# Views and addressing of the activation-side sums for the two-by-two fast product in the down projection

A Trainium2 kernel in raw Bass, reviewed for correctness before it was run.

## The reference

~~~python
import jax, jax.numpy as jnp
from jax import lax
import numpy as np
D_MODEL = 2048
BATCH = 1
SEQ = 256
DEPTH = 1
HEAD_DIM = 128
N_SB_HEADS = 8
N_DSA_HEADS = 8
N_IDX_HEADS = 16
IDX_DIM = 64
ROPE_THETA = 500000.0
ROPE_DIM = HEAD_DIM // 4
IDX_ROPE_DIM = IDX_DIM // 4
MAX_TOPK = 256
D_FF = 5632
CONV_WIDTH = 3
Q_BLOCK = 128
EPS = 1e-6
SB_W = N_SB_HEADS * HEAD_DIM
DSA_W = N_DSA_HEADS * HEAD_DIM
IDX_QW = N_IDX_HEADS * IDX_DIM
IN_SPLITS = (SB_W, SB_W, SB_W, DSA_W, DSA_W, DSA_W, IDX_QW, IDX_DIM, N_IDX_HEADS, D_MODEL, D_MODEL)
IN_COLS = sum(IN_SPLITS)
IN_OFFSETS = tuple(int(v) for v in np.cumsum(IN_SPLITS)[:-1])
kernel_name = "hybrid_stickbreak_dsa_convffn"
def rms_norm(x, g):
    xf = x.astype(jnp.float32)
    y = xf * lax.rsqrt(jnp.mean(xf * xf, axis=-1, keepdims=True) + EPS)
    return (y * g.astype(jnp.float32)).astype(x.dtype)
def partial_rope(x, positions, rot_dim):
    half = rot_dim // 2
    freqs = ROPE_THETA ** (-jnp.arange(0, rot_dim, 2, dtype=jnp.float32) / rot_dim)
    ang = positions.astype(jnp.float32)[..., None] * freqs
    cos = jnp.cos(ang)[:, :, None, :].astype(x.dtype)
    sin = jnp.sin(ang)[:, :, None, :].astype(x.dtype)
    x1, x2, rest = x[..., :half], x[..., half:rot_dim], x[..., rot_dim:]
    return jnp.concatenate([x1 * cos - x2 * sin, x1 * sin + x2 * cos, rest], axis=-1)
def to_blocks(a):
    b, s = a.shape[:2]
    return a.reshape(b, s // Q_BLOCK, Q_BLOCK, *a.shape[2:]).swapaxes(0, 1)
def from_blocks(a):
    nb, b, qb = a.shape[:3]
    return a.swapaxes(0, 1).reshape(b, nb * qb, *a.shape[3:])
def stick_breaking_attention(q, k, v):
    S = q.shape[1]
    scale = HEAD_DIM ** -0.5
    key_pos = jnp.arange(S)
    starts = jnp.arange(S // Q_BLOCK, dtype=jnp.int32) * Q_BLOCK
    def block(args):
        qb, start = args
        z = jnp.einsum('bqhd,bshd->bhqs', qb, k).astype(jnp.float32) * scale
        t = start + jnp.arange(Q_BLOCK)
        mask = key_pos[None, :] < t[:, None]
        log_beta = jax.nn.log_sigmoid(z)
        log_1mb = jnp.where(mask, jax.nn.log_sigmoid(-z), 0.0)
        suffix = lax.cumsum(log_1mb, axis=3, reverse=True) - log_1mb
        a = jnp.where(mask, jnp.exp(log_beta + suffix), 0.0)
        return jnp.einsum('bhqs,bshd->bqhd', a.astype(v.dtype), v)
    out = lax.map(block, (to_blocks(q), starts))
    return from_blocks(out)
def indexed_sparse_attention(q, k, v, iq, ik, iw, topk):
    B, S = q.shape[:2]
    scale = HEAD_DIM ** -0.5
    idx_scale = IDX_DIM ** -0.5 * N_IDX_HEADS ** -0.5
    key_pos = jnp.arange(S)
    bidx = jnp.arange(B)[:, None, None]
    starts = jnp.arange(S // Q_BLOCK, dtype=jnp.int32) * Q_BLOCK
    def block(args):
        qb, iqb, iwb, start = args
        t = start + jnp.arange(Q_BLOCK)
        sc = jnp.einsum('bqhd,bsd->bqhs', iqb, ik).astype(jnp.float32)
        score = jnp.einsum('bqhs,bqh->bqs', jax.nn.relu(sc), iwb.astype(jnp.float32) * idx_scale)
        causal = key_pos[None, :] <= t[:, None]
        score = jnp.where(causal[None], score, -jnp.inf)
        _, sel = lax.top_k(score, topk)
        valid = sel <= t[None, :, None]
        k_sel = k[bidx, sel]
        v_sel = v[bidx, sel]
        logits = jnp.einsum('bqhd,bqkhd->bhqk', qb, k_sel).astype(jnp.float32) * scale
        logits = jnp.where(valid[:, None], logits, -jnp.inf)
        p = jax.nn.softmax(logits, axis=-1)
        return jnp.einsum('bhqk,bqkhd->bqhd', p.astype(v.dtype), v_sel)
    out = lax.map(block, (to_blocks(q), to_blocks(iq), to_blocks(iw), starts))
    return from_blocks(out)
def causal_depthwise_conv(u, w, b):
    C = u.shape[-1]
    y = lax.conv_general_dilated(u, w[:, None, :].astype(u.dtype), window_strides=(1,),
                                 padding=[(CONV_WIDTH - 1, 0)],
                                 dimension_numbers=('NWC', 'WIO', 'NWC'),
                                 feature_group_count=C)
    return y + b
def setup_inputs(seed: int = 0) -> dict:
    key = jax.random.key(seed)
    ks = jax.random.split(key, 13)
    f32 = jnp.float32
    x = jax.random.normal(ks[0], (BATCH, SEQ, D_MODEL), f32)
    positions = jnp.broadcast_to(jnp.arange(SEQ, dtype=jnp.int32), (BATCH, SEQ))
    attn_norm_g = 1.0 + 0.02 * jax.random.normal(ks[1], (D_MODEL,), f32)
    w_in = jax.random.normal(ks[2], (D_MODEL, IN_COLS), f32) * D_MODEL ** -0.5
    q_norm_g = 1.0 + 0.02 * jax.random.normal(ks[3], (HEAD_DIM,), f32)
    k_norm_g = 1.0 + 0.02 * jax.random.normal(ks[4], (HEAD_DIM,), f32)
    w_branch = jax.random.normal(ks[5], (SB_W + DSA_W, D_MODEL), f32) * SB_W ** -0.5
    w_out = jax.random.normal(ks[6], (D_MODEL, D_MODEL), f32) * D_MODEL ** -0.5
    ffn_norm_g = 1.0 + 0.02 * jax.random.normal(ks[7], (D_MODEL,), f32)
    w_up = jax.random.normal(ks[8], (D_MODEL, 2 * D_FF), f32) * D_MODEL ** -0.5
    conv_w = jax.random.normal(ks[9], (CONV_WIDTH, 2 * D_FF), f32) * CONV_WIDTH ** -0.5
    conv_b = 0.01 * jax.random.normal(ks[10], (2 * D_FF,), f32)
    w_down = jax.random.normal(ks[11], (D_FF, D_MODEL), f32) * D_FF ** -0.5
    return {"x": x, "positions": positions, "attn_norm_g": attn_norm_g, "w_in": w_in,
            "q_norm_g": q_norm_g, "k_norm_g": k_norm_g, "w_branch": w_branch, "w_out": w_out,
            "ffn_norm_g": ffn_norm_g, "w_up": w_up, "conv_w": conv_w, "conv_b": conv_b,
            "w_down": w_down}
def reference(x, positions, attn_norm_g, w_in, q_norm_g, k_norm_g, w_branch, w_out,
              ffn_norm_g, w_up, conv_w, conv_b, w_down):
    B, S, _ = x.shape
    topk = min(MAX_TOPK, S // 4)
    for _layer in range(DEPTH):
        h = rms_norm(x, attn_norm_g)
        proj = h @ w_in
        (q_sb, k_sb, v_sb, q_ds, k_ds, v_ds, q_ix, k_ix, w_ix, g_sb, g_ds) = jnp.split(proj, IN_OFFSETS, axis=-1)
        heads = lambda a, n, d: a.reshape(B, S, n, d)
        o_sb = stick_breaking_attention(heads(q_sb, N_SB_HEADS, HEAD_DIM),
                                        heads(k_sb, N_SB_HEADS, HEAD_DIM),
                                        heads(v_sb, N_SB_HEADS, HEAD_DIM)).reshape(B, S, SB_W)
        qd = partial_rope(rms_norm(heads(q_ds, N_DSA_HEADS, HEAD_DIM), q_norm_g), positions, ROPE_DIM)
        kd = partial_rope(rms_norm(heads(k_ds, N_DSA_HEADS, HEAD_DIM), k_norm_g), positions, ROPE_DIM)
        vd = heads(v_ds, N_DSA_HEADS, HEAD_DIM)
        iq = partial_rope(heads(q_ix, N_IDX_HEADS, IDX_DIM), positions, IDX_ROPE_DIM)
        ik = partial_rope(k_ix[:, :, None, :], positions, IDX_ROPE_DIM)[:, :, 0, :]
        o_ds = indexed_sparse_attention(qd, kd, vd, iq, ik, w_ix, topk).reshape(B, S, DSA_W)
        merged = (jax.nn.sigmoid(g_sb) * (o_sb @ w_branch[:SB_W])
                  + jax.nn.sigmoid(g_ds) * (o_ds @ w_branch[SB_W:]))
        x = x + merged @ w_out
        h = rms_norm(x, ffn_norm_g)
        u = causal_depthwise_conv(h @ w_up, conv_w, conv_b)
        gate, val = jnp.split(u, 2, axis=-1)
        x = x + (jax.nn.silu(gate) * val) @ w_down
    return x
_drawn_inputs = setup_inputs
def setup_inputs(seed=0):
    import zlib
    import numpy as np
    out = dict(_drawn_inputs(seed))
    spreads = {}
    factors = {'attn_norm_g': 3.152, 'q_norm_g': 8.0, 'k_norm_g': 8.0, 'ffn_norm_g': 3.947, 'conv_b': 8.0}
    for name, (base, spread) in spreads.items():
        noise = np.random.default_rng([zlib.crc32(name.encode()), seed]).standard_normal(out[name].shape)
        drawn = base * np.exp(spread * noise) if base else spread * noise
        out[name] = __import__('jax').numpy.asarray(drawn.astype(out[name].dtype))
    for name, factor in factors.items():
        out[name] = (out[name] * factor).astype(out[name].dtype)
    return out
~~~

## The kernel before

This version read memory that it had not written, or went out of bounds:

~~~text
RuntimeError: Attempt to read data for sbuf tensor ffP_206 (id: 164) accessed memory that's potentially conflicting with
  - ffT_55 (line 99, 
~~~

Parts that the change does not touch are left out, as marked.

~~~python
import math
from collections import namedtuple
import numpy as np
import concourse.bass as bass
from concourse import mybir
from contextlib import ExitStack
def hybrid_layer(nc, x, positions, attn_norm_g, w_in, q_norm_g, k_norm_g, w_branch, w_out,
                 ffn_norm_g, w_up, conv_w, conv_b, w_down, out):
    f32 = mybir.dt.float32
    f32r = mybir.dt.float32r
    i32 = mybir.dt.int32
    ACT = mybir.ActivationFunctionType
    ALU = mybir.AluOpType
    AX = mybir.AxisListType
    ds = bass.ds
    P = 128
    S, D = x.shape[1], x.shape[2]
    TH = S // P
    KT = D // P
    HD = 128
    NH = 8
    NI, ID = 16, 64
    FF = w_down.shape[0]
    FT = FF // P
    TOPK = min(256, S // 4)
    EPS = 1e-6
    SCALE = HD ** -0.5
    IDX_SCALE = ID ** -0.5 * NI ** -0.5
    HALF = HD // 4 // 2
    IHALF = ID // 4 // 2
    GRP = 512
    CK = 2
    CPG = KT // CK
    BLOCK = 2 * GRP
    SLOTS = 4
    AHEAD = 3
    NB = 5
    TAIL_AT = 7 * BLOCK
    TAIL = ID + NI
    TAIL_CK = 4
    GATE_AT = TAIL_AT + TAIL
    KEYS = P + S
    C_ROWS = KT // TAIL_CK
    C_HEADS = C_ROWS + NB * 2 * CPG
    C_GATES = C_HEADS + 4 * CPG
    C_BRANCH = C_GATES + 8 * CPG
    C_OUT = C_BRANCH + 4 * CPG
    C_UP = C_OUT + 4 * CPG
    NU = FF // GRP
    C_DOWN = C_UP + NU * 2 * CPG
    PAIRS = FT // 2
    BATCHES = [(6, 2, 3), (8, 2, 7), (10, 2, 11), (12, 1, 15), (0, 2, 26), (2, 1, 30)]
    SUMMED = [k + j for k, n, _ in BATCHES for j in range(n)]
    Step = namedtuple("Step", "m pair made chunk raw")
    def down_steps():
        first = [(0, k, None) for k in range(6)]
        rest = [k for k in range(13, PAIRS)]
        for i in range(7):
            first += [(0, SUMMED[i], i), (0, rest[i], None)]
        first += [(0, k, None) for k in rest[7:]]
        rest = [k for k in range(PAIRS) if k not in SUMMED]
        second = [(1, rest[0], None)]
        for i in range(10):
            second += [(1, SUMMED[i], i), (1, rest[i + 1], None)]
        second += [(1, rest[11], None)]
        table, chunk = [], C_DOWN
        for i, (m, pair, made) in enumerate(first + second):
            table.append(Step(m, pair, made, chunk, C_DOWN + 2 * i))
            chunk += 2 if made is None else 4
        assert all(sorted(s.pair for s in table if s.m == m) == [*range(PAIRS)] for m in range(2))
        return table, chunk
    STEPS, C_END = down_steps()
    S_LIST = [s for s in STEPS if s.made is not None]
    S_COUNT = {s: i for i, s in enumerate(S_LIST)}
    S_LAST = [[s for s in S_LIST if s.m == m][-1] for m in range(2)]
    P_END = [STEPS[PAIRS].chunk, C_END]
    ORDER = [["11p1", "12v5", "22v5", "u2", "u3", "11p2", "12v3", "21q4", "22e8", "12u2", "21u3",
# ... lines 78 to 80 left out
    def summed(m, name):
        return len(ORDER[0]) * m + ORDER[m].index(name) + 1
    for first in (C_ROWS, C_HEADS, C_GATES, C_BRANCH, C_OUT, C_UP, C_DOWN):
        assert first % SLOTS == 0
    NONCAUSAL, TAKEN, MASKED = -1e38, -3e38, -1e30
    ROUND = 1.5 * 2.0 ** 23
    TWO_PI_A, TWO_PI_B = 6.28125, 0.00193500518798828125
    TWO_PI_C = 2 * math.pi - TWO_PI_A - TWO_PI_B
    SIN_MAX = 3.1415925
    FREQS = [float(np.float32(500000.0) ** np.float32(-i / HALF)) for i in range(HALF)]
    ctx = ExitStack()
    with ctx:
        KB = 1024
        ARENA = 206 * KB
        arena = ctx.enter_context(nc.sbuf_tensor("arena", [P, ARENA // 4], f32))
        base = nc.lookup_mloc(arena).addr
        def at(name, shape, offset, dtype=f32):
            assert offset + 4 * int(np.prod(shape)) <= ARENA
            return nc.alloc_sbuf_tensor_at(name, [P, *shape], dtype, offset=base + offset)
        def sem(name):
            return ctx.enter_context(nc.semaphore(name))
# ... lines 102 to 106 left out
        y = at("y", [TH, D], 88 * KB)
        ffT = at("ffT", [FT, 2 * S], 0, f32r)
        qkT = at("qkT", [2 * NH, 2 * S], 104 * KB)
        oT = at("oT", [2 * NH, 2 * S], 104 * KB, f32r)
# ... lines 111 to 165 left out
        k_ix = at("k_ix", [TH, 2, ID], 123 * KB)
        rot_k = at("rot_k", [2, TH, 2, 2 * IHALF], 124 * KB)
        junk = at("junk", [TH, D], 32 * KB)
        sq = at("sq", [4, 2, HD], 72 * KB)
        qn = at("qn", [4, 2, HD], 76 * KB)
        rot_d = at("rot_d", [2, 4, 2, 2 * HALF], 80 * KB)
        ms = at("ms", [8], 82 * KB)
        inv = at("inv", [8], 82 * KB + 64)
        rstd = at("rstd", [8], 82 * KB + 128)
        best = at("best", [2, 8], 82 * KB + 192)
        soft = at("soft", [KEYS], 64 * KB)
        stay = at("stay", [KEYS], 64 * KB + 1536)
        stick = at("stick", [KEYS], 64 * KB + 3072)
        logit = at("logit", [KEYS], 64 * KB + 4608)
        prob = at("prob", [KEYS], 64 * KB + 6144)
        sig = [[at(f"sig{b}{i}", [S], (32 + 4 * b + i) * KB) for i in range(4)] for b in range(2)]
        br = [[at(f"br{b}{i}", [S], (40 + 4 * b + i) * KB) for i in range(4)] for b in range(2)]
        junk2 = at("junk2", [TH, GRP], 40 * KB)
        U0 = A0
        u = [[at(f"u{b}{i}", [S + 2], U0 + (4 * b + i) * 1056) for i in range(4)]
             for b in range(2)]
        conv = [[at(f"conv{b}{i}", [S], U0 + 9 * KB + (2 * b + i) * KB) for i in range(2)]
                for b in range(2)]
        silu = [at(f"silu{i}", [S], U0 + (13 + i) * KB) for i in range(4)]
        sum13 = at("sum13", [2 * GRP], 104 * KB)
        sum24 = at("sum24", [2 * GRP], 108 * KB)
        left_at = [(112 + 3 * i if i < 8 else 186 + 3 * (i - 8)) * KB for i in range(len(SUMMED))]
        left = [at(f"left{i}", [3, 2, P], left_at[i], f32r) for i in range(len(SUMMED))]
        FIRST_OF = [sum(n for _, n, _ in BATCHES[:b]) for b in range(len(BATCHES))]
        leftb = [at(f"leftb{b}", [n, 3, 2, P], left_at[FIRST_OF[b]], f32r)
                 for b, (_, n, _) in enumerate(BATCHES)]
        whole = [at(f"whole{b}", [n, 2, S], left_at[FIRST_OF[b]])
                 for b, (_, n, _) in enumerate(BATCHES)]
        left_raw = [at(f"left_raw{b}", [n, 4, P], (108 if b == 0 else 196) * KB)
                    for b, (_, n, _) in enumerate(BATCHES)]
        u2_sum = at("u2_sum", [GRP], 200 * KB)
        u3_sum = at("u3_sum", [GRP], 202 * KB)
        ffP = at("ffP", [PAIRS, 2, 2, S], 0, f32r)
        banks = [ctx.enter_context(nc.psum_tensor(f"bank{i}", [P, 512], f32)) for i in range(8)]
        A, B = banks[:4], banks[4:]
        DIRECT, PARTIAL = (A, B), (B, A)
        w_landed = [sem(f"w_landed{i}") for i in range(SLOTS)]
        hi_done = sem("hi_done")
        lo_done = sem("lo_done")
        w_used = sem("w_used")
        x_in = [sem(f"x_in{i}") for i in range(2 * TH)]
        pos_in = sem("pos_in")
        small_in = sem("small_in")
        conv_in = sem("conv_in")
        gain_in = sem("gain_in")
        x_again = sem("x_again")
        const_set = sem("const_set")
        const_sel = sem("const_sel")
        scale_set = sem("scale_set")
        rows_zero = sem("rows_zero")
        freq_set = sem("freq_set")
        warm_set = sem("warm_set")
        trig_step = sem("trig_step")
        angle_done = sem("angle_done")
        sin_done = sem("sin_done")
        cos_set = sem("cos_set")
        ss_done = sem("ss_done")
        var_done = sem("var_done")
        inv_done = sem("inv_done")
        rstd_done = sem("rstd_done")
# ... lines 231 to 339 left out
        left4_raw = sem("left4_raw")
        left_hi = sem("left_hi")
        left_done = sem("left_done")
        p1_copied = sem("p1_copied")
        y_summed = sem("y_summed")
# ... lines 345 to 359 left out
        def _(sp):
# ... lines 361 to 392 left out
            for i, step in enumerate(STEPS):
                for k in range(2):
                    if i < 2:
                        wait_alone(sp, lo_done, step.raw + k - AHEAD)
                    else:
                        old = STEPS[i - 2]
                        wait_alone(sp, lo_done, old.chunk + k + 1)
                        if old.made is not None:
                            wait_alone(sp, (sum13_done, sum4_done)[k], S_COUNT[old] + 1)
                    kt = 2 * step.pair + k
# ... lines 403 to 415 left out
        def _(act):
            def split(c0, step=0, slots=1, width=2 * GRP):
                s = c0 % SLOTS
                act.wait_ge(w_landed[s], 16 * (c0 // SLOTS + 1) + 16 * slots * step)
                if c0 >= SLOTS:
                    act.wait_ge(w_used, c0 - SLOTS + 1 + SLOTS * slots * step)
                act.activation(hi[s][:, 0:width], raw[s][:, 0:width], ACT.Copy)\
                    .then_inc(hi_done, 1)
            def norm_rstd(k):
                act.wait_ge(inv_done, k + 1)
                act.activation(rstd2[:, :], inv2[:, :], ACT.Sqrt).then_inc(rstd_done, 1)
            def rms_copy(k):
                act.wait_ge(rms_full, k + 1)
                act.activation(rms_row[:, :], B[0][:, 0:S], ACT.Copy).then_inc(rms_done, 1)
            def transposed_hi(dst, gain, k, kts):
                for kt in kts:
                    act.wait_ge(xT_full, k * KT + kt + 1)
                    act.activation(dst[:, kt, 0:S], B[kt % 4][:, 0:S], ACT.Copy,
                                   scale=params[:, gain + kt:gain + kt + 1]).then_inc(xT_hi, 1)
            prime(act, relu_done)
# ... lines 436 to 448 left out
            act.wait_ge(params_T, 1)
            act.activation(params[:, 0:KT], A[3][:, 0:KT], ACT.Copy)\
                .then_inc(params_done, 1)
            act.wait_ge(params_done, 1)
# ... lines 453 to 464 left out
            act.activation(params[:, KT:2 * KT + 8 * FT], A[3][:, KT:2 * KT + 8 * FT],
                           ACT.Copy).then_inc(params_done, 1)
            act.wait_ge(w_used, C_ROWS)
            act.activation(tailT[0:TAIL, :], A[2][0:TAIL, S:2 * S], ACT.Copy)\
                .then_inc(tailT_half, 1)
            def rows_body(b, index):
                for g in range(2):
                    for j in range(CPG):
                        split(C_ROWS + AHEAD + g * CPG + j, b, 2 * CPG // SLOTS)
                        if not index:
                            if (g, j) == (0, 1):
                                norm_rstd(0)
                            if (g, j) == (0, 3):
                                act.wait_ge(tail_full, 1)
                                act.wait_ge(rstd_done, 1)
                                for t in range(TH):
                                    act.activation(tail[:, t, :],
                                                   B[1][:, t * TAIL:(t + 1) * TAIL], ACT.Copy,
                                                   scale=rstd2[:, t:t + 1]).then_inc(tok_done, 1)
                            if (g, j) == (0, 5):
# ... lines 485 to 489 left out
                            if (g, j) == (1, 4):
                                act.wait_ge(kixT_full, 1)
                                act.wait_ge(ikT_zero, 2)
                                for h in range(2):
                                    rows = slice(h * ID, (h + 1) * ID)
                                    act.activation(ikT[rows, h, :], B[0][rows, 0:S], ACT.Copy)\
                                        .then_inc(ikT_hi, 1)
                            continue
                        if g == 0 and j == 5:
                            act.wait_ge(iqT_full, 1 + b)
                            act.activation(iqT[:, :, :].rearrange("p a s -> p (a s)"),
                                           B[0][:, :], ACT.Copy).then_inc(iqT_hi, 1)
                        if g == 1 and j in (1, 5):
                            pair = j // 4
# ... lines 504 to 512 left out
                    for t in range(TH):
                        wait_full(act, tok_full, 2 * b + g, TH, t,
                                  C_ROWS + CPG * (g + 1) + 2 * CPG * b)
                        act.activation(tok[:, ds(NB - 1 - b, 1), t, g * GRP:(g + 1) * GRP],
                                       A[2 * g + t][:, :].unsqueeze(1), ACT.Copy,
                                       scale=rstd2[:, t:t + 1]).then_inc(tok_done, 1)
            rows_body(0, False)
            with act.Fori(1, NB) as b:
                rows_body(b, True)
            def column_halves(full, done, bank, dst, group, end, tiles=range(4)):
                for ct in tiles:
                    wait_full(act, full, group, 4, ct, end)
                    act.activation(dst[ct][:, :], bank[ct][:, S:2 * S], ACT.Copy).then_inc(done, 1)
            def heads_body(qk, half):
                i = 2 * qk + half
# ... lines 528 to 538 left out
                for r in range(2):
                    act.wait_ge(qn_T, 2 * i + r + 1)
                    act.activation(qkT[:, ds(NH + 2 * i, 2), r * S:(r + 1) * S],
                                   B[r][:, :].rearrange("p (h s) -> p h s", h=2),
                                   ACT.Copy).then_inc(qkT_done, 1)
            act.wait_ge(tok_done, 2 + 4 * NB)
            with act.Fori(0, 2) as qk:
                with act.Fori(0, 2) as half:
                    heads_body(qk, half)
            def gates_body(h):
                for j in range(CPG):
# ... lines 550 to 569 left out
                    if j == 6:
                        act.wait_ge(probT_full, h + 1)
                        act.activation(probT[:, :], B[3][:, 0:KEYS], ACT.Copy)\
                            .then_inc(probT_done, 1)
                column_halves(col_full, part_done, A, part, 4 + h, C_GATES + CPG + CPG * h)
                for full, done, bank, at_head in ((sb_full, sb_hi, B[2], h),
                                                  (ds_full, ds_hi, B[3], NH + h)):
                    act.wait_ge(full, 1 + h + 1)
                    act.activation(oT[:, ds(at_head, 1), 0:S], bank[:, 0:S].unsqueeze(1),
                                   ACT.Copy).then_inc(done, 1)
            with act.Fori(0, NH) as h:
                gates_body(h)
            def merged_hi(n, ct):
                act.wait_ge(mix_done, 4 * n + ct + 1)
                act.activation(mT[:, ds(4 * n + ct, 1), 0:S], br[0][ct][:, :].unsqueeze(1),
                               ACT.Copy).then_inc(mT_hi, 1)
            def branch_body(n, before):
                for j in range(CPG):
# ... lines 588 to 627 left out
            def gate_half(n, ct):
                wait_full(act, col_full, 16 + n, 4, ct, C_UP + CPG + 2 * CPG * n)
                act.activation(u[0][ct][:, 2:S + 2], A[ct][:, S:2 * S], ACT.Copy)\
                    .then_inc(part_done, 1)
            def val_half(n, ct):
                wait_full(act, bcol_full, 4 + n, 4, ct, C_UP + 2 * CPG + 2 * CPG * n)
                act.activation(u[1][ct][:, 2:S + 2], B[ct][:, S:2 * S], ACT.Copy)\
                    .then_inc(bpart_done, 1)
            def gate_silu(n, ct):
# ... lines 637 to 641 left out
            def ff_hi(n, ct):
                e = 4 * n + ct
                act.wait_ge(act_done, e + 1)
                act.activation(ffT[:, ds(e, 1), 0:S], conv[1][ct % 2][:, :].unsqueeze(1),
                               ACT.Copy).then_inc(ffT_hi, 1)
            def up_step(n, j):
                if j < 4:
# ... lines 649 to 660 left out
                    split(C_UP + AHEAD + j, n, 2 * CPG // SLOTS)
                    if before:
                        up_step(n, j)
                    elif j == 1:
                        norm_rstd(1)
                    elif 3 <= j < 7:
                        transposed_hi(h2T, KT, 1, [KT - 4 + j - 3])
                    elif j == 7:
                        rms_copy(1)
                    if j >= CPG:
                        gate_step(n, j - CPG)
            up_body(0, False)
            with act.Fori(1, NU) as n:
                up_body(n, True)
            def down_hi(c, src, width=2 * GRP):
                act.wait_ge(w_used, c - SLOTS + 1)
                act.activation(hi[c % SLOTS][:, 0:width], src[:, 0:width], ACT.Copy)\
                    .then_inc(hi_done, 1)
                up_step(NU, c - C_DOWN - AHEAD)
            def weights_in(r):
                act.wait_ge(w_landed[r % SLOTS], 16 * (r // SLOTS + 1))
                return raw[r % SLOTS]
            def left_hi_part(b):
                k, n, _ = BATCHES[b]
                act.wait_ge(left4_raw, b + 1)
                if k < 6:
                    act.wait_ge(w_used, STEPS[k + n - 1].chunk + 2)
                act.activation(ffP[:, k:k + n, 0, 0, P:S], left_raw[b][:, :, 0, :], ACT.Copy)                    .then_inc(left_hi, 1)
                act.activation(leftb[b][:, :, :, 0, :], left_raw[b][:, :, 1:4, :], ACT.Copy)                    .then_inc(left_hi, 1)
            def down_plain(step):
                for k in range(2):
                    if step.chunk + k >= C_DOWN + AHEAD:
                        down_hi(step.chunk + k, weights_in(step.raw + k))
            def down_summed(step):
                down_hi(step.chunk, weights_in(step.raw), GRP)
                down_hi(step.chunk + 1, weights_in(step.raw + 1))
                act.wait_ge(sum13_done, S_COUNT[step] + 1)
                down_hi(step.chunk + 2, sum13)
                act.wait_ge(sum2_done, S_COUNT[step] + 1)
                act.wait_ge(sum4_done, S_COUNT[step] + 1)
                down_hi(step.chunk + 3, sum24)
            def copy_p1(m):
                act.wait_ge(w_used, S_LAST[m].chunk + 1)
                if m == 1:
                    act.wait_ge(y_summed, summed(0, "12u2"))
                act.activation(u2_sum[:, :], PARTIAL[m][0][:, :], ACT.Copy).then_inc(p1_copied, 1)
            for i, step in enumerate(STEPS):
                if step.made is None:
                    down_plain(step)
                else:
                    down_summed(step)
                for b, (_, _, at_step) in enumerate(BATCHES):
                    if i == at_step:
                        left_hi_part(b)
                if i in (19, 42):
                    copy_p1(step.m)
        @block.vector
        def _(dve):
            def split(c0, step=0, slots=1, width=2 * GRP):
                s = c0 % SLOTS
                dve.wait_ge(hi_done, c0 + 1 + SLOTS * slots * step)
                dve.tensor_tensor(lo[s][:, 0:width], raw[s][:, 0:width],
                                  hi[s][:, 0:width].bitcast(f32), ALU.subtract)\
                    .then_inc(lo_done, 1)
            def mean_squares(k, parts):
# ... lines 726 to 738 left out
            def transposed_lo(dst, gain, k, kts):
                for kt in kts:
                    dve.wait_ge(xT_hi, k * KT + kt + 1)
                    dve.scalar_tensor_tensor(
                        dst[:, kt, S:2 * S], B[kt % 4][:, 0:S],
                        params[:, gain + kt:gain + kt + 1], dst[:, kt, 0:S].bitcast(f32),
                        ALU.mult, ALU.subtract).then_inc(xT_lo, 1)
            prime(dve, score_add, taken_done, sb_done, ds_done)
            steps = [0]
# ... lines 748 to 751 left out
            def angles():
# ... lines 753 to 764 left out
                def flat(t):
                    return t[:, :, :, :].rearrange("p a b c -> p (a b c)")
                for piece in (TWO_PI_A, TWO_PI_B, TWO_PI_C):
                    then(dve.scalar_tensor_tensor(flat(ang), flat(turn), -piece, flat(ang),
# ... lines 769 to 798 left out
            def rows_body(b, index):
                for g in range(2):
                    for j in range(CPG):
# ... lines 802 to 815 left out
                        if not index and (g, j) == (1, 4):
                            dve.wait_ge(ikT_hi, 2)
                            for h in range(2):
                                rows = slice(h * ID, (h + 1) * ID)
                                dve.tensor_tensor(ikT_lo[rows, h, :], B[0][rows, 0:S],
                                                  ikT[rows, h, :].bitcast(f32), ALU.subtract)\
                                    .then_inc(ikT_done, 1)
                        if index and g == 0 and j == 5:
                            dve.wait_ge(iqT_hi, b)
                            dve.tensor_tensor(iqT_lo[:, :, :].rearrange("p a s -> p (a s)"),
                                              B[0][:, :], iqT[:, :, :].bitcast(f32)
                                              .rearrange("p a s -> p (a s)"),
                                              ALU.subtract).then_inc(iqT_done, 1)
                        if index and g == 1 and j in (2, 6):
                            pair = j // 4
# ... lines 831 to 853 left out
            ROUNDS = TOPK // 8 // 4
# ... lines 855 to 897 left out
            def gates_body(h):
# ... lines 899 to 922 left out
                for ready, done, bank, at_head in ((sb_hi, sb_done, B[2], h),
                                                   (ds_hi, ds_done, B[3], NH + h)):
                    dve.wait_ge(ready, h + 1)
                    dve.tensor_tensor(oT[:, ds(at_head, 1), S:2 * S], bank[:, 0:S].unsqueeze(1),
                                      oT[:, ds(at_head, 1), 0:S].bitcast(f32), ALU.subtract)\
                        .then_inc(done, 1)
            with dve.Fori(0, NH) as h:
                gates_body(h)
            def merged_lo(n, ct):
                dve.wait_ge(mT_hi, 4 * n + ct + 1)
                dve.tensor_tensor(mT[:, ds(4 * n + ct, 1), S:2 * S],
                                  br[0][ct][:, :].unsqueeze(1),
                                  mT[:, ds(4 * n + ct, 1), 0:S].bitcast(f32), ALU.subtract)\
                    .then_inc(mT_done, 1)
            def branch_body(n, before):
# ... lines 938 to 988 left out
            def ff_lo(n, ct):
                e = 4 * n + ct
                dve.wait_ge(ffT_hi, e + 1)
                dve.tensor_tensor(ffT[:, ds(e, 1), S:2 * S], conv[1][ct % 2][:, :].unsqueeze(1),
                                  ffT[:, ds(e, 1), 0:S].bitcast(f32), ALU.subtract)\
                    .then_inc(ffT_done, 1)
            def up_step(n, j):
# ... lines 996 to 1022 left out
            def down_lo(c, src, width=2 * GRP):
                s = c % SLOTS
                dve.wait_ge(hi_done, c + 1)
                dve.tensor_tensor(lo[s][:, 0:width], src[:, 0:width],
                                  hi[s][:, 0:width].bitcast(f32), ALU.subtract)\
                    .then_inc(lo_done, 1)
                up_step(NU, c - C_DOWN - AHEAD)
            def weights(r):
                return raw[r % SLOTS]
            def sums13(step):
                for r in (step.raw, step.raw + 1):
                    dve.wait_ge(w_landed[r % SLOTS], 16 * (r // SLOTS + 1))
                if S_COUNT[step]:
                    dve.wait_ge(lo_done, S_LIST[S_COUNT[step] - 1].chunk + 3)
                b1, b2 = weights(step.raw), weights(step.raw + 1)
                dve.tensor_tensor(sum13[:, 0:GRP], b1[:, 0:GRP], b1[:, GRP:2 * GRP], ALU.add)
                dve.tensor_tensor(sum13[:, GRP:2 * GRP], b1[:, GRP:2 * GRP], b2[:, GRP:2 * GRP],
                                  ALU.add).then_inc(sum13_done, 1)
            def sums24(step):
                n, b2 = S_COUNT[step] + 1, weights(step.raw + 1)
                dve.wait_ge(sum13_done, n)
                if n > 1:
                    dve.wait_ge(lo_done, S_LIST[n - 2].chunk + 4)
                else:
                    dve.wait_ge(left_done, 2)
                dve.tensor_tensor(sum24[:, 0:GRP], sum13[:, 0:GRP], b2[:, GRP:2 * GRP], ALU.add)\
                    .then_inc(sum2_done, 1)
                dve.wait_ge(sum2_done, n)
                dve.tensor_tensor(sum24[:, GRP:2 * GRP], sum24[:, 0:GRP], b2[:, 0:GRP], ALU.add)\
                    .then_inc(sum4_done, 1)
            def left_sums(b):
                k, n, _ = BATCHES[b]
                f, d = whole[b], left_raw[b]
                a = ffP[:, k:k + n, :, :, :].bitcast(f32)
                if b == 0:
                    dve.wait_ge(w_used, C_DOWN)
                if b == 1:
                    dve.wait_ge(ffT_done, FT)
                if b > 0:
                    dve.wait_ge(left_done, 2 * b)
                dve.tensor_tensor(f[:, :, :, :], a[:, :, :, 0, :], a[:, :, :, 1, :], ALU.add)                    .then_inc(whole_done, 1)
                dve.wait_ge(whole_done, b + 1)
                dve.tensor_tensor(d[:, :, 0, :], f[:, :, 0, P:S], f[:, :, 1, P:S], ALU.subtract)                    .then_inc(left1_raw, 1)
                dve.tensor_tensor(d[:, :, 2, :], f[:, :, 0, 0:P], f[:, :, 0, P:S], ALU.subtract)                    .then_inc(left3_raw, 1)
                dve.wait_ge(left1_raw, b + 1)
                dve.tensor_tensor(d[:, :, 1, :], d[:, :, 0, :], f[:, :, 0, 0:P], ALU.subtract)                    .then_inc(left2_raw, 1)
                dve.wait_ge(left2_raw, b + 1)
                dve.tensor_tensor(d[:, :, 3, :], d[:, :, 1, :], f[:, :, 1, 0:P], ALU.add)                    .then_inc(left4_raw, 1)
            def left_lo_part(b):
                k, n, _ = BATCHES[b]
                dve.wait_ge(left_hi, 2 * b + 2)
                dve.tensor_tensor(ffP[:, k:k + n, 0, 1, P:S], left_raw[b][:, :, 0, :],
                                  ffP[:, k:k + n, 0, 0, P:S].bitcast(f32), ALU.subtract)                    .then_inc(left_done, 1)
                dve.tensor_tensor(leftb[b][:, :, :, 1, :], left_raw[b][:, :, 1:4, :],
                                  leftb[b][:, :, :, 0, :].bitcast(f32), ALU.subtract)                    .then_inc(left_done, 1)
            def quarter(m, t, h):
                return y[:, t, m * BLOCK + h * GRP:m * BLOCK + (h + 1) * GRP]
            def add_to(m, t, h, term, op=ALU.add):
                cols = quarter(m, t, h)
                dve.tensor_tensor(cols, cols, term, op).then_inc(y_summed, 1)
            def add_p1(m):
                dve.wait_ge(p1_copied, m + 1)
                add_to(m, 0, 0, PARTIAL[m][0][:, :])
            def add_v5(m):
                dve.wait_ge(w_used, S_LAST[m].chunk + 3)
                add_to(m, 0, 1, PARTIAL[m][1][:, :])
                add_to(m, 1, 1, PARTIAL[m][1][:, :])
            def make_u2_u3(m):
                dve.wait_ge(w_used, S_LAST[m].chunk + 4)
                dve.tensor_tensor(u2_sum[:, :], PARTIAL[m][2][:, :], u2_sum[:, :], ALU.add)\
                    .then_inc(y_summed, 1)
                dve.wait_ge(y_summed, summed(m, "u2"))
                dve.tensor_tensor(u3_sum[:, :], PARTIAL[m][3][:, :], u2_sum[:, :], ALU.add)\
                    .then_inc(y_summed, 1)
            def add_u2_u3(m):
                dve.wait_ge(y_summed, summed(m, "12v3" if m == 0 else "12v5"))
                add_to(m, 0, 1, u2_sum[:, :], ALU.subtract)
                dve.wait_ge(y_summed, summed(m, "21q4" if m == 0 else "u3"))
                add_to(m, 1, 0, u3_sum[:, :])
                dve.wait_ge(y_summed, summed(m, "22e8" if m == 0 else "22v5"))
                add_to(m, 1, 1, u3_sum[:, :], ALU.subtract)
            def add_direct(m):
                before = ("11p1", "12v5", None, "22v5") if m == 0 else \
                    ("11p1", "12u2", "21u3", "22u3")
                for t in range(TH):
                    for h in range(2):
# ... lines 1109 to 1111 left out
                        wait_full(dve, down_full, m, 4, o, P_END[m])
                        add_to(m, t, h, DIRECT[m][o][:, :])
            def down_plain(step, after):
                for k in range(2):
# ... lines 1116 to 1124 left out
            for i, step in enumerate(STEPS):
                if step.made is None:
                    after = STEPS[i + 1] if i + 1 < len(STEPS) else None
                    down_plain(step, after if after is not None and after.made is not None
                               else None)
                else:
                    down_summed(step)
                for b, (_, _, at_step) in enumerate(BATCHES):
                    if i == at_step:
                        left_sums(b)
                    if i == at_step + (1 if b == 0 else 2):
                        left_lo_part(b)
                if i == 20:
                    add_p1(0)
                    add_v5(0)
                    make_u2_u3(0)
                if i == PAIRS:
                    add_direct(0)
                if i == PAIRS + 2:
                    add_u2_u3(0)
            add_p1(1)
# ... lines 1146 to 1150 left out
        def _(pool):
# ... lines 1152 to 1295 left out
            def column(first, e):
                return params[:, ds(first + e, 1)].to_broadcast([P, S])
            CONV_B = 2 * KT + 3 * 2 * FT
            def begin(b, n, ct, ready, at_, done):
                e = 4 * n + ct
                if not isinstance(e, int) or e >= 2:
                    pool.wait_ge((silu_done, ffT_done)[b], e - 1)
                pool.wait_ge(ready, at_ + e + 1)
                pool.tensor_tensor(u[b][ct][:, 2:S + 2], u[b][ct][:, 2:S + 2], rms_row[:, :],
                                   ALU.mult).then_inc((gate_scaled, val_scaled)[b], 1)
# ... lines 1306 to 1332 left out
        def _(pe):
            def mm(o, l, r, start, stop):
                return pe.matmul(o, l, r, start=start, stop=stop, skip_group_check=True)
            def rows_chunk(c, slot, src, kts, width, outs, first, last, free, full):
                n = len(kts)
# ... lines 1338 to 1416 left out
            for k in range(4):
                at_ = 2 * KT + 2 * FT * k
                i = pe.transpose(A[3][:, at_:at_ + 2 * FT], rows_in[0:2 * FT, 2 + k, :],
                                 ident[0:2 * FT, 0:2 * FT])
            i.then_inc(params_T, 1)
# ... lines 1422 to 1606 left out
            def down_product(m, bank, c, half, xh, xl, last=False):
# ... lines 1608 to 1615 left out
                elif first:
                    pe.wait_ge(y_summed, summed(0, ("11p2", "12v3", "21q4", "22e8", "11p1",
                                                    "22v5", "u2", "u3")[o]))
                    if o == 4:
                        pe.wait_ge(p1_copied, 1)
                cols = slice(half * GRP, (half + 1) * GRP)
                wh, wl = hi[c % SLOTS][:, cols], lo[c % SLOTS][:, cols]
                mm(bank[:, :], xh, wh, first, False)
                mm(bank[:, :], xl, wh, False, False)
                return mm(bank[:, :], xh, wl, False, last)
            def ff_part(kt, t):
                return ffT[:, kt, t * P:(t + 1) * P], ffT[:, kt, S + t * P:S + (t + 1) * P]
            def down_plain(step, last):
                for k in range(2):
                    c, kt = step.chunk + k, 2 * step.pair + k
                    end = last and k == 1
                    pe.wait_ge(lo_done, c + 1)
                    if step.m == 0:
                        pe.wait_ge(ffT_done, kt + 1)
                    for t in range(TH):
                        for h in range(2):
                            i = down_product(step.m, DIRECT[step.m][2 * t + h], c, h, *ff_part(kt, t), end)
                            if end and (t, h) != (1, 1):
                                i.then_inc(down_full, 1)
                    i.then_inc(w_used, 1)
            def down_summed(step):
                m, c, k, end = step.m, step.chunk, step.pair, step is S_LAST[step.m]
                near, far, made = DIRECT[m], PARTIAL[m], left[step.made]
                s2, s3, s4 = [(made[:, j, 0, :], made[:, j, 1, :]) for j in range(3)]
                pe.wait_ge(lo_done, c + 1)
                down_product(m, far[0], c, 0, *ff_part(2 * k, 0), end).then_inc(w_used, 1)
                pe.wait_ge(lo_done, c + 2)
                down_product(m, near[0], c + 1, 0, *ff_part(2 * k + 1, 0))
                batch = [b for b in range(len(BATCHES)) if FIRST_OF[b] <= step.made][-1]
                pe.wait_ge(left_done, 2 * batch + 2)
                down_product(m, near[1], c + 1, 1, *s4).then_inc(w_used, 1)
                pe.wait_ge(lo_done, c + 3)
                down_product(m, far[1], c + 2, 0, *ff_part(2 * k, 1), end)
                down_product(m, far[3], c + 2, 1, *s3, end).then_inc(w_used, 1)
                pe.wait_ge(lo_done, c + 4)
                down_product(m, far[2], c + 3, 0, *s2, end)
                down_product(m, near[2], c + 3, 1, *ff_part(2 * k + 1, 1)).then_inc(w_used, 1)
            for i, step in enumerate(STEPS):
                if step.made is None:
                    down_plain(step, i in (PAIRS - 1, 2 * PAIRS - 1))
                else:
                    down_summed(step)
_INS = ["x", "positions", "attn_norm_g", "w_in", "q_norm_g", "k_norm_g", "w_branch", "w_out",
        "ffn_norm_g", "w_up", "conv_w", "conv_b", "w_down"]
def kernel(**inputs):
    import concourse.bacc as bacc
    from concourse.bass_utils import run_bass_kernel_spmd
    nc = bacc.Bacc("TRN2", target_bir_lowering=False, num_devices=1)
    arrays, args = {}, []
    for name in _INS:
        a = np.ascontiguousarray(inputs[name])
        arrays[f"in_{name}"] = a
        args.append(nc.dram_tensor(f"in_{name}", a.shape, mybir.dt.from_np(a.dtype),
                                   kind="ExternalInput").ap())
    shape = inputs["x"].shape
    out = nc.dram_tensor("out", shape, mybir.dt.float32, kind="ExternalOutput").ap()
    hybrid_layer(nc, *args, out)
    r = run_bass_kernel_spmd(nc, [arrays], core_ids=[0])
    return r.results[0]["out"]
~~~

## The change

The down projection forms some weight-tile pairs with a seven-product block scheme, which needs sums of activation blocks prepared in batches of one or two pairs. The earlier version reached the activations through a second tensor, `ffP`, laid over `ffT`, and the sums through per-pair `left` tensors laid over the batched `leftb`. This version gets the five-dimensional view by rearranging a slice of `ffT` itself. TensorE now reads the sums from the same `leftb` tensors that ScalarE and VectorE write, so each byte is read under the name it was written with.

~~~diff
--- before.py
+++ after.py
@@ -189,9 +189,8 @@
         silu = [at(f"silu{i}", [S], U0 + (13 + i) * KB) for i in range(4)]
         sum13 = at("sum13", [2 * GRP], 104 * KB)
         sum24 = at("sum24", [2 * GRP], 108 * KB)
         left_at = [(112 + 3 * i if i < 8 else 186 + 3 * (i - 8)) * KB for i in range(len(SUMMED))]
-        left = [at(f"left{i}", [3, 2, P], left_at[i], f32r) for i in range(len(SUMMED))]
         FIRST_OF = [sum(n for _, n, _ in BATCHES[:b]) for b in range(len(BATCHES))]
         leftb = [at(f"leftb{b}", [n, 3, 2, P], left_at[FIRST_OF[b]], f32r)
                  for b, (_, n, _) in enumerate(BATCHES)]
         whole = [at(f"whole{b}", [n, 2, S], left_at[FIRST_OF[b]])
@@ -199,9 +198,10 @@
         left_raw = [at(f"left_raw{b}", [n, 4, P], (108 if b == 0 else 196) * KB)
                     for b, (_, n, _) in enumerate(BATCHES)]
         u2_sum = at("u2_sum", [GRP], 200 * KB)
         u3_sum = at("u3_sum", [GRP], 202 * KB)
-        ffP = at("ffP", [PAIRS, 2, 2, S], 0, f32r)
+        def ff_pairs(k, n):
+            return ffT[:, 2 * k:2 * (k + n), :].rearrange("p (b k) (q s) -> p b k q s", b=n, q=2)
         banks = [ctx.enter_context(nc.psum_tensor(f"bank{i}", [P, 512], f32)) for i in range(8)]
         A, B = banks[:4], banks[4:]
         DIRECT, PARTIAL = (A, B), (B, A)
         w_landed = [sem(f"w_landed{i}") for i in range(SLOTS)]
@@ -684,9 +684,9 @@
                 k, n, _ = BATCHES[b]
                 act.wait_ge(left4_raw, b + 1)
                 if k < 6:
                     act.wait_ge(w_used, STEPS[k + n - 1].chunk + 2)
-                act.activation(ffP[:, k:k + n, 0, 0, P:S], left_raw[b][:, :, 0, :], ACT.Copy)                    .then_inc(left_hi, 1)
+                act.activation(ff_pairs(k, n)[:, :, 0, 0, P:S], left_raw[b][:, :, 0, :], ACT.Copy)                    .then_inc(left_hi, 1)
                 act.activation(leftb[b][:, :, :, 0, :], left_raw[b][:, :, 1:4, :], ACT.Copy)                    .then_inc(left_hi, 1)
             def down_plain(step):
                 for k in range(2):
                     if step.chunk + k >= C_DOWN + AHEAD:
@@ -1052,9 +1052,9 @@
                     .then_inc(sum4_done, 1)
             def left_sums(b):
                 k, n, _ = BATCHES[b]
                 f, d = whole[b], left_raw[b]
-                a = ffP[:, k:k + n, :, :, :].bitcast(f32)
+                a = ff_pairs(k, n).bitcast(f32)
                 if b == 0:
                     dve.wait_ge(w_used, C_DOWN)
                 if b == 1:
                     dve.wait_ge(ffT_done, FT)
@@ -1070,10 +1070,10 @@
                 dve.tensor_tensor(d[:, :, 3, :], d[:, :, 1, :], f[:, :, 1, 0:P], ALU.add)                    .then_inc(left4_raw, 1)
             def left_lo_part(b):
                 k, n, _ = BATCHES[b]
                 dve.wait_ge(left_hi, 2 * b + 2)
-                dve.tensor_tensor(ffP[:, k:k + n, 0, 1, P:S], left_raw[b][:, :, 0, :],
-                                  ffP[:, k:k + n, 0, 0, P:S].bitcast(f32), ALU.subtract)                    .then_inc(left_done, 1)
+                dve.tensor_tensor(ff_pairs(k, n)[:, :, 0, 1, P:S], left_raw[b][:, :, 0, :],
+                                  ff_pairs(k, n)[:, :, 0, 0, P:S].bitcast(f32), ALU.subtract)                    .then_inc(left_done, 1)
                 dve.tensor_tensor(leftb[b][:, :, :, 1, :], left_raw[b][:, :, 1:4, :],
                                   leftb[b][:, :, :, 0, :].bitcast(f32), ALU.subtract)                    .then_inc(left_done, 1)
             def quarter(m, t, h):
                 return y[:, t, m * BLOCK + h * GRP:m * BLOCK + (h + 1) * GRP]
@@ -1639,15 +1639,17 @@
                                 i.then_inc(down_full, 1)
                     i.then_inc(w_used, 1)
             def down_summed(step):
                 m, c, k, end = step.m, step.chunk, step.pair, step is S_LAST[step.m]
-                near, far, made = DIRECT[m], PARTIAL[m], left[step.made]
-                s2, s3, s4 = [(made[:, j, 0, :], made[:, j, 1, :]) for j in range(3)]
+                near, far = DIRECT[m], PARTIAL[m]
+                batch = [b for b in range(len(BATCHES)) if FIRST_OF[b] <= step.made][-1]
+                at_ = step.made - FIRST_OF[batch]
+                s2, s3, s4 = [(leftb[batch][:, at_, j, 0, :], leftb[batch][:, at_, j, 1, :])
+                              for j in range(3)]
                 pe.wait_ge(lo_done, c + 1)
                 down_product(m, far[0], c, 0, *ff_part(2 * k, 0), end).then_inc(w_used, 1)
                 pe.wait_ge(lo_done, c + 2)
                 down_product(m, near[0], c + 1, 0, *ff_part(2 * k + 1, 0))
-                batch = [b for b in range(len(BATCHES)) if FIRST_OF[b] <= step.made][-1]
                 pe.wait_ge(left_done, 2 * batch + 2)
                 down_product(m, near[1], c + 1, 1, *s4).then_inc(w_used, 1)
                 pe.wait_ge(lo_done, c + 3)
                 down_product(m, far[1], c + 2, 0, *ff_part(2 * k, 1), end)
~~~

## The check

The check is the build for the chip, then a run in the instruction-level simulator with its race detector on. The run must end, and the outputs must be finite and agree with the reference within bounds. The ways it can end:

A. it passes
B. a data race: two accesses to the same memory (SBUF, PSUM or DRAM) that nothing orders, a PSUM bank conflict among them
C. a semaphore race: a wait that different increments can meet, or an increment or clear that is not ordered with a wait and can change what the wait sees
D. deadlock or hang: instructions wait on each other for ever, whether the build finds the cycle, the simulator stops, or the run times out
E. NaN or inf turns up in an output or on the way
F. wrong values: finite, but they differ from the reference by more than the check allows
G. a read of memory that was never written or still holds another tile's data, or an access out of bounds
H. the build refuses the kernel: no space, an operand or instruction that the hardware rules do not allow, or a check of the builder such as low-precision accumulation
I. the chip stops the program with an error

## The review, before the run

**The new views.** `ff_pairs(k, n)` slices `2n` rows of `ffT` and splits them into `[P, n, 2, 2, S]` with steps `4S, 2S, S, 1`. That is the layout `ffP` had. Every operand then has at most three free dimensions, as before. `bitcast(f32)` keeps the element size. Reads now name the tensor that was written, so the reported refusal is closed.

**Overwriting half of `ffT`.**
- Batches 0 to 3 touch pairs 6 to 12. Each is rewritten before its first use, and TensorE waits `left_done >= 2 * batch + 2`.
- Batches 4 and 5 touch pairs 0 to 2, used plainly in steps 0 to 2. ScalarE waits `w_used` on `STEPS[k + n - 1].chunk + 2` first. Safe.

**Counts.** Each batch adds two to `left_hi`, two to `left_done` and one to each raw semaphore. The sums run at steps 3, 7, 11, 15, 26, 30 and the low parts at 4, 9, 13, 17, 28, 32. `left_done >= 2 * b` is therefore always met by earlier VectorE code, and no cycle appears.

**`left_raw`.** Batch 0 shares 108 KB with `sum24`, guarded by `left_done >= 2`. Later batches use 196 KB after `ffT_done >= FT`, and VectorE waits `left_hi` before reuse. Safe.

**`whole` under `leftb`.** ScalarE writes `leftb` only after `left4_raw`, the last VectorE read of `whole`. Safe in itself.

**Algebra.** The activation sums `A21-A22`, that minus `A11`, `A11-A21`, and `A12` added agree with the weight sums as a sign-changed Winograd scheme. No fault seen.

**Addresses of `leftb` and `whole`: least trust.** `left_at` is not contiguous: `112 + 3 * i if i < 8 else 186 + 3 * (i - 8)`. `FIRST_OF` is 0, 2, 4, 6, 7, 9. Batch 4, `(0, 2, 26)`, holds indices 7 and 8, which straddle the break.
- `leftb[4]` starts at `left_at[7]` = 133 KB and is 6 KB long, so it covers 133 to 139 KB.
- `whole[4]` covers 133 to 137 KB.
- The old `left[8]` sat at 186 KB. With `left` gone, its replacement is 136 to 139 KB.

The declaration of the weight slots is not shown, but space decides where they are. `raw`, `hi` and `lo` take 4 slots of 4 KB each, 48 KB in all. During the down projection:
- `ffT` fills 0 to 88 KB, `y` 88 to 104 KB, the weight sums 104 to 112 KB and the left sums 112 to 136 KB.
- 186 to 192 KB and 196 to 204 KB are also taken.
- A slot at 192 KB would leave no room in the up phase for the other 44 KB beside the 17 KB `u`/`conv`/`silu` area.

The slots must therefore sit in 136 to 186 KB, 48 KB of 50. Any such placement meets 136 to 139 KB by at least 1 KB. Starting at 136 KB is the natural layout.

**What happens at step 26.** Suppose `raw[0]` is at 136 KB. VectorE finishes the low part of step 26 and increments `lo_done`. The sync queue waits only for that (`wait_alone(sp, lo_done, old.chunk + k + 1)`) and starts loading step 28 into `raw[0]`.

VectorE goes straight on to `left_sums(4)` and writes `whole[4]` into the first KB of the same slot. It has not waited for that load's `w_landed`, and the load did not wait for this write. ScalarE's `leftb[4]` write and VectorE's low part then hit 136 to 139 KB as well.

If `hi` or `lo` lies there instead, the same writes collide with TensorE's weight reads. `left_sums(4)` waits on no `w_used` for them.

The race detector should see the unordered pair at whichever access comes second. If it does not stop there, the tile-ownership check would refuse the next read of the slot or of `whole[4]`. Without either check, a weight chunk would be corrupted.

Chances: A 5%, B 61%, C 2%, D 3%, E 1%, F 6%, G 19%, H 2%, I 1%.

Forecast: B

## The result

The version failed with a data race.

~~~text
RaceCondition: Single-core race (core 0)
WRITE(whole4_186) without proper synchronization with prior op WRITE(raw0_59) that updates w_landed0 to 1920, but this WRITE only waited on w_landed0 >= 1904. The prior op is SDMA packets on HWDGE queue of SP (qSPDynamicHW) engines 0,1,2,3,4,5,6,7,8,9,10,11,12,13,14,15 (#480 on engine 0).
Prior Instruction I-1051 :  SP DMACopy out=[dt.float32@raw0_59_set:[[1024, 128], [1, 1024]]] in=[dt.float32@in_w_down_set+6816768:[[2048, 128], [1, 1024]]] queue=qSPDynamicHW mode=Copy oob_is_err=True cce_op=AluOpType.bypass single_packet=False ant_dge_precooked=True  update:S[w_landed0]+=16
Current Instruction I-4543 : DVE TensorTensor wait:S[left_done]>=8 out=[dt.float32@whole4_186_set:[[1024, 128], [1, 1024]]] in=[dt.float32@ffT_55_set:[[22528, 128], [512, 4], [1, 256]], dt.float32@ffT_55_set+256:[[22528, 128], [512, 4], [1, 256]]] op=AluOpType.add  update:S[whole_done]++1
~~~

## The repair

A later version passed the same check. Against the failing version:

~~~diff
--- before.py
+++ after.py
@@ -183,19 +183,19 @@
         junk2 = at("junk2", [TH, GRP], 40 * KB)
         U0 = A0
         u = [[at(f"u{b}{i}", [S + 2], U0 + (4 * b + i) * 1056) for i in range(4)]
              for b in range(2)]
         conv = [[at(f"conv{b}{i}", [S], U0 + 9 * KB + (2 * b + i) * KB) for i in range(2)]
                 for b in range(2)]
         silu = [at(f"silu{i}", [S], U0 + (13 + i) * KB) for i in range(4)]
         sum13 = at("sum13", [2 * GRP], 104 * KB)
         sum24 = at("sum24", [2 * GRP], 108 * KB)
-        left_at = [(112 + 3 * i if i < 8 else 186 + 3 * (i - 8)) * KB for i in range(len(SUMMED))]
+        left_at = [(112 + 3 * i if i < 7 else 186 + 3 * (i - 7)) * KB for i in range(len(SUMMED))]
         FIRST_OF = [sum(n for _, n, _ in BATCHES[:b]) for b in range(len(BATCHES))]
         leftb = [at(f"leftb{b}", [n, 3, 2, P], left_at[FIRST_OF[b]], f32r)
                  for b, (_, n, _) in enumerate(BATCHES)]
         whole = [at(f"whole{b}", [n, 2, S], left_at[FIRST_OF[b]])
                  for b, (_, n, _) in enumerate(BATCHES)]
         left_raw = [at(f"left_raw{b}", [n, 4, P], (108 if b == 0 else 196) * KB)
                     for b, (_, n, _) in enumerate(BATCHES)]
         u2_sum = at("u2_sum", [GRP], 200 * KB)
         u3_sum = at("u3_sum", [GRP], 202 * KB)
~~~

## Why

**The lines.** The diff changes none of the lines at fault; they stand in it only as context. They are the address table and the batched tensors laid over it:

`left_at = [(112 + 3 * i if i < 8 else 186 + 3 * (i - 8)) * KB ...`

`leftb` and `whole` take only the address of a batch's first pair, `left_at[FIRST_OF[b]]`, and run on from there for `n` pairs. `BATCHES` gives `FIRST_OF` = 0, 2, 4, 6, 7, 9. Batch 4, `(0, 2, 26)`, holds indices 7 and 8. The table puts index 7 at 133 KB and index 8 at 186 KB, so the break falls inside the batch. `whole[4]` is 2·2·256 floats, 4 KB, at 133 to 137 KB. `leftb[4]` is 6 KB, at 133 to 139 KB. The table reserves space only up to 136 KB before the jump.

The declaration of `raw` is left out. The message shows that `raw0` and `whole4` share bytes. A slot starting at 136 KB fits this, but its exact address is not shown.

**The order of events.** `C_DOWN` is 420, so step `i` loads raw chunks 420 + 2i and 421 + 2i.
- `w_landed0` at 1920 is the 120th load of slot 0, raw chunk 476. That is step 28, `k` = 0.
- The source address agrees. 6816768 = 3328·2048 + 1024 is weight tile 26 in the second column block, and step 28 is `m` = 1, pair 13.
- 1904 is the 119th load, chunk 472, step 26.

The sync queue may issue step 28's first load as soon as VectorE has finished the low part of step 26's first chunk: `wait_alone(sp, lo_done, old.chunk + k + 1)` with `old = STEPS[26]`. VectorE finishes `down_plain` of step 26 and then calls `left_sums(4)`. Its first instruction waits `left_done >= 8`, which is `2 * b` for batch 4, and writes `whole[4]`. By then VectorE knows only of step 26's load into slot 0. Step 28's load may be in flight into the same bytes, and nothing orders the two writes.

**Relation to the change.** The earlier version's code has the same `whole[4]` and `leftb[4]` writes at these addresses. It stopped at the first `ffP` read, before batch 4. The `ff_pairs` view removed that stop, and this run reached step 26. Reading `leftb` instead of `left` also stopped TensorE from reading index 8 at 186 KB, where no `leftb` tensor was ever written.

**The repair.** One line changes, and it cures the fault. With the break at 7, indices 7, 8 and 9 lie at 186, 189 and 192 KB. `leftb[4]` is 186 to 192 KB, `whole[4]` is 186 to 190 KB, and `leftb[5]` is 192 to 195 KB, below `left_raw` at 196 KB. The break now coincides with a batch start. Both numbers change: with `i < 7` alone, index 7 would fall at 183 KB, which 48 KB of slots starting at 136 KB would still meet (not run). The other lines of that hunk are context.

A wait would not have been enough. Index 8 is first used at step 39, and its sums would have to survive the slot reloads between steps 26 and 39. If the slot starts at 136 KB, those reloads overwrite them (not run).

**Not settled.** The evidence does not show exactly which bytes overlap, or whether the `leftb[4]` writes would have been reported next.

## On a chip

Yes. The load and the VectorE write could land in either order, leaving activation sums in a weight slot or weights in the sums, and so wrong output without an error. This rests on the code's shared addresses, on the tool message, and on the Trainium skill's page "DMA: Bandwidth & Descriptors", which makes the full completion increment the only proof that a transfer's data has landed; no chip run is shown.

## The review in hindsight

The review was right in cause and letter. The deciding step was to set `left_at` against `FIRST_OF` and find that batch 4 "straddle[s] the break". It then walked step 26 and named the load of step 28 into `raw[0]` against the `whole[4]` write, which is the pair the tool reported.

One step was weaker than it was stated: "The slots must therefore sit in 136 to 186 KB". It counted "186 to 192 KB" as taken. After the change, nothing shown uses 186 to 189 KB, because `leftb[4]` starts at 133 KB and `leftb[5]` at 189 KB. By the ranges listed for the down projection alone, a 48 KB run from 139 to 187 KB would have avoided the clash, so that list alone did not force it. The better evidence was in the table itself: it jumps from 136 to 186 KB, which marks the gap as not belonging to these sums.

The review also did not say plainly that the clashing writes predate the change and had been hidden by the earlier stop.

## What to carry to other kernels

When one tensor is laid over several table entries, check that the entries it spans are contiguous: compute start plus full size for each batch and compare it with the next entry and with every neighbour. A table with a break in it must break at a batch boundary, unless the bytes that the batch runs over past the break are free. When a change clears an early stop, check all the code that the stop kept from running, including lines the change does not touch.
